# A change to a kernel

A Trainium2 kernel in raw Bass. Each change is traced through the code before it is run; then its result is given, and at the end why.

## The inputs

From the reference program:

~~~python
D_MODEL = 1024
BATCH = 1
SEQ = 2048
DEPTH = 1
CHUNK = 64
RET_HEADS = 4
RET_DK = 128
RET_DV = 128
GDN_HEADS = 4
GDN_DK = 128
GDN_DV = 128
CONV_WIDTH = 4
D_FF = 4 * D_MODEL
ROPE_BASE = 10000.0
NORM_EPS = 1e-6
RET_QK_W = RET_HEADS * RET_DK
RET_W = RET_HEADS * RET_DV
GDN_QK_W = GDN_HEADS * GDN_DK
GDN_W = GDN_HEADS * GDN_DV
MIX_W = RET_W + GDN_W
CONV_CH = 2 * GDN_QK_W + GDN_W
D_IN = 2 * RET_QK_W + 2 * RET_W + 2 * GDN_QK_W + 2 * GDN_W + 2 * GDN_HEADS
N_MOD = 6
kernel_name = "hybrid_retention_gdn_adaln_block"
_drawn_inputs = setup_inputs
def setup_inputs(seed: int = 0) -> dict:
    key = jax.random.key(seed)
    ks = jax.random.split(key, 20)
    f32 = jnp.float32
    nrm = lambda k, shape, s: jax.random.normal(k, shape, f32) * s
    dt = jnp.exp(jax.random.uniform(ks[7], (DEPTH, GDN_HEADS), f32, np.log(1e-3), np.log(1e-1)))
    return {
        "x": nrm(ks[0], (BATCH, SEQ, D_MODEL), 1.0),
        "c": nrm(ks[1], (BATCH, D_MODEL), 1.0),
        "ada_w": nrm(ks[2], (DEPTH, D_MODEL, N_MOD * D_MODEL), 0.5 * D_MODEL ** -0.5),
        "ada_b": nrm(ks[3], (DEPTH, N_MOD * D_MODEL), 0.02),
        "norm_mix_w": 1.0 + nrm(ks[4], (DEPTH, D_MODEL), 0.02),
        "w_in": nrm(ks[5], (DEPTH, D_MODEL, D_IN), D_MODEL ** -0.5),
        "conv_w": nrm(ks[6], (DEPTH, CONV_WIDTH, CONV_CH), CONV_WIDTH ** -0.5),
        "a_log": jnp.log(jax.random.uniform(ks[8], (DEPTH, GDN_HEADS), f32, 1.0, 16.0)),
        "dt_bias": dt + jnp.log(-jnp.expm1(-dt)),
        "ret_norm_w": 1.0 + nrm(ks[9], (DEPTH, RET_W), 0.02),
        "gdn_norm_w": 1.0 + nrm(ks[10], (DEPTH, GDN_DV), 0.02),
        "w_out": nrm(ks[11], (DEPTH, MIX_W, D_MODEL), MIX_W ** -0.5),
        "norm_mlp_w": 1.0 + nrm(ks[12], (DEPTH, D_MODEL), 0.02),
        "w_ff1": nrm(ks[13], (DEPTH, D_MODEL, D_FF), D_MODEL ** -0.5),
        "w_ff2": nrm(ks[14], (DEPTH, D_FF, D_MODEL), D_FF ** -0.5),
        "norm_final_w": 1.0 + nrm(ks[15], (D_MODEL,), 0.02),
    }
def setup_inputs(seed=0):
    import zlib
    import numpy as np
    out = dict(_drawn_inputs(seed))
    spreads = {}
    factors = {'norm_mix_w': 8.0,
     'a_log': 2.884,
     'ret_norm_w': 28.47,
     'gdn_norm_w': 27.304,
     'norm_mlp_w': 21.592,
     'norm_final_w': 7.884}
    for name, (base, spread) in spreads.items():
        noise = np.random.default_rng([zlib.crc32(name.encode()), seed]).standard_normal(out[name].shape)
        drawn = base * np.exp(spread * noise) if base else spread * noise
        out[name] = __import__('jax').numpy.asarray(drawn.astype(out[name].dtype))
    for name, factor in factors.items():
        out[name] = (out[name] * factor).astype(out[name].dtype)
    return out
~~~

## The kernel

This version passes the check below. Parts that the changes do not touch are left out, as marked.

~~~python
from contextlib import ExitStack
import numpy as np
import concourse.bass as bass
from concourse import mybir
ACT = mybir.ActivationFunctionType
ALU = mybir.AluOpType
AX = mybir.AxisListType
F32 = mybir.dt.float32
F32R = mybir.dt.float32r
P = 128
D = 1024
SEQ = 2048
NT = 512
NB = SEQ // NT
KT = D // P
HEADS = 4
SUB = NT // P
# ... lines 18 to 22 left out
HIST = TAPS - 1
UNIT = 8
GK, GQ, GV, RK, RQ, RV, RG, GZ = range(UNIT)
# ... lines 26 to 32 stand in the diff
PAR = PAR_MASK + P
# ... lines 34 to 42 stand in the diff
unit_start conv_steps tanh_k tanh_q tanh_v tanh_rg tanh_gz y_k y_q y_v y_rg y_gz
swap_k swap_q rot_cos_k rot_sin_k rot_cos_q rot_sin_q rot_k rot_q
gstrict d_out gc_out d_exp gc_exp d_mask beta_d
# ... lines 46 to 53 left out
def build(nc, xT, w_all, w_gate, ada_w, c_col, ada_b, norms, par, masks, cos, sin, gate_par, out):
    ctx = ExitStack()
    with ctx:
        def sb(name, shape, dt=F32):
            return ctx.enter_context(nc.sbuf_tensor(name, shape, dt))
        S = {n: ctx.enter_context(nc.semaphore(n)) for n in SEMAPHORES}
        hT = sb("hT", [P, 2, KT, NT], F32R)
        mT = sb("mT", [P, 2, KT, NT], F32R)
        w2 = sb("w2", [P, 2, HALVES, 4 * P], F32R)
        raw = sb("raw", [P, NRAW, KT * P])
        x1 = sb("x1", [P, KT, NT])
# ... lines 65 to 67 left out
        mixing = sb("mixing", [P, 16, NT])
# ... lines 69 to 71 left out
        pg = sb("pg", [P, 3, HIST + NT])
        pr = sb("pr", [P, 5, NT])
        gts = sb("gts", [P, 2, NT])
# ... lines 75 to 80 stand in the diff
        para = sb("para", [P, HEADS, PAR])
        cur = sb("cur", [P, PAR])
        gb = sb("gb", [P, HEADS, 2 * SUB])
# ... lines 84 to 91 left out
        wg = sb("wg", [P, KT, 8])
        wgs = sb("wgs", [P, 2, KT, 8], F32R)
        ident, ones, upper, strict = (consts[:, i, :] for i in range(4))
        mod = ab[:, 0:48]
        A1, B1, GA, A2, B2, GM, WF = (ab[:, 48 + i * KT:48 + (i + 1) * KT] for i in range(7))
        ccol = ab[:, 104:112]
        adab = ab[:, 112:160]
        nrm = small[:, 0:24]
# ... lines 100 to 111 left out
        scol = small[:, 208:216]
        stmp = small[:, 216:224]
        acc = ctx.enter_context(nc.psum_tensor("acc", [P, 2, 512], F32))
        pm = ctx.enter_context(nc.psum_tensor("pm", [P, 6, 512], F32))
        bA, bB, bC, bD_, bE, bF = (pm[:, i, :] for i in range(6))
# ... lines 117 to 119 left out
        def by_sub(ap):
            return ap.rearrange("p (t c) -> p t c", t=SUB)
        def over_tokens(col4):
            return col4.unsqueeze(2).to_broadcast([P, SUB, P])
        def over_subs(m):
            return m.unsqueeze(1).to_broadcast([P, SUB, P])
        sqrow, dg = th, swp
        def tile_of(b, phase_tile):
            return UNIT + TILES_PER_BLOCK * b + phase_tile
        def proj_of(b, u):
            return UNIT + HEADS * UNIT * b + UNIT * u
        OUT0 = HEADS * UNIT
        FF0 = OUT0 + KT
        def norm_no(b, which):
# ... lines 134 to 149 stand in the diff
            e.dma_start(ab[:, 112:160], ada_b).then_inc(S["mod_par_in"], 16)
            e.dma_start(nrm, norms).then_inc(S["mod_par_in"], 16)
# ... lines 152 to 173 stand in the diff
                        load(quarter_of(b, 0) + q, i, q * 4 + i)
            for i in range(2):
                load(quarter_of(NB, 0), i, i)
        @block.tensor
        def _(e):
            def step(q, i, half, k, x, bank, first, last):
                local = 2 * i + half
                if k == 0:
                    e.wait_ge(S["w_lo"], 8 * q + local + 1)
                slot = local % HALVES
                whi = w2[:, 0, slot, k * P:(k + 1) * P]
                wlo = w2[:, 1, slot, k * P:(k + 1) * P]
                e.matmul(bank, whi, x[:, 0, :], start=first, stop=False)
                e.matmul(bank, whi, x[:, 1, :], start=False, stop=False)
                m = e.matmul(bank, wlo, x[:, 0, :], start=False, stop=last)
# ... lines 189 to 195 stand in the diff
                e.wait_ge(S["diag_ready"], n + 1)
                e.matmul(bA, ones, dg, start=True, stop=True).then_inc(S["row_ready"], 1)
            def gate_columns(m, hn):
                e.wait_ge(S["h_lo"], KT * (hn + 1))
                for t in range(SUB):
                    o = bB[:, 32 + 8 * t:40 + 8 * t]
                    for k in range(KT):
                        hi, lo = hT[:, 0, k, t * P:(t + 1) * P], hT[:, 1, k, t * P:(t + 1) * P]
                        e.matmul(o, hi, wgs[:, 0, k, :], start=k == 0, stop=False)
                        e.matmul(o, hi, wgs[:, 1, k, :], start=False, stop=False)
                        mm = e.matmul(o, lo, wgs[:, 0, k, :], start=False, stop=k == KT - 1)
                mm.then_inc(S["gate_out"], 1)
            def four(bank, lhs, rhs):
                for t in range(SUB):
                    m = e.matmul(sub(bank, t), sub(lhs, t), sub(rhs, t), start=True, stop=True)
                return m
            def turn(bank, x):
# ... lines 213 to 225 stand in the diff
                        e.wait_ge(S["gstrict"], n + 1)
                        for t in range(SUB):
                            m = e.matmul(sub(bA, t), sub(gs, t), upper, start=True, stop=True)
# ... lines 229 to 304 left out
                    if s in range(47, 63, 4):
                        t = (s - 47) // 4
                        e.wait_ge(S["r_ready"], SUB * n + t + 1)
                        e.matmul(sub(bE, t), sub(U, t), rv_[:, 0, :], start=True, stop=True).then_inc(S["tr_out"], 1)
                    if s in range(49, 65, 4):
                        t = (s - 49) // 4
                        e.wait_ge(S["vnew_ready"], SUB * n + t + 1)
                        if t == 0:
                            e.wait_ge(S["kd_ready"], n + 1)
# ... lines 314 to 329 stand in the diff
            for s in range(UNIT * KT):
                i, k = s // KT, s % KT
# ... lines 332 to 346 stand in the diff
                for j in range(KT):
                    if j >= 2:
                        e.wait_ge(S["out_evac"], KT * b + j - 1)
# ... lines 350 to 355 stand in the diff
                        if i >= 2 or after == "ff1":
                            e.wait_ge(S["ff1_evac"], NG * FFG * b + FFG * g + i - 1)
                        elif after == "ff2":
                            e.wait_ge(S["ff2_evac"], 2 * NG * FFG * b + 2 * FFG * (g - 1) - 1 + i)
                        else:
                            e.wait_ge(S["out_evac"], KT * (b + 1))
                        for k in range(KT):
                            if after == "out" and i == 0:
                                e.wait_ge(S["h_lo"], KT * (2 + 2 * b) + k + 1)
                            step(q, i, k // 4, k % 4, mT[:, :, k, :], acc[:, i % 2, :], k == 0, k == KT - 1)
                def ff2(q, g, par, after):
                    e.wait_ge(S["hid_lo"], NG * FFG * b + FFG * (g + 1))
                    for o in range(2 * FFG):
                        if o >= 2 or after == "ff2":
                            e.wait_ge(S["ff2_evac"], 2 * NG * FFG * b + 2 * FFG * g + o - 1)
                        else:
                            e.wait_ge(S["ff1_evac"], NG * FFG * b + FFG * (g + 2) - 1 + o)
                        for k in range(FFG):
                            step(q, o // 2, o % 2, k, hid[:, par, :, k, :], acc[:, o % 2, :], k == 0, k == FFG - 1)
                ffq = quarter_of(b, FF0)
# ... lines 376 to 378 left out
                with e.Fori(0, ff_pairs) as r:
                    ff1(ffq + 3 + 4 * r, 2 * r + 2, 0, "ff2")
                    ff2(ffq + 4 + 4 * r, 2 * r + 1, 1, "ff1")
                    ff1(ffq + 5 + 4 * r, 2 * r + 3, 1, "ff2")
                    ff2(ffq + 6 + 4 * r, 2 * r + 2, 0, "ff1")
                ff2(ffq + 2 * NG - 1, NG - 1, 1, "ff2")
                stats(norm_no(b, 2))
        @block.scalar
# ... lines 387 to 405 stand in the diff
                    e.wait_ge(S["xn_ready"], KT * hn + j + 1)
                    if j >= 2:
                        e.wait_ge(S["h_lo"], KT * hn + j - 1)
                    e.activation(io[:, 2 + j % 2, :], io[:, j % 2, :], ACT.Identity, scale=A[:, j:j + 1],
                                 bias=B[:, j:j + 1]).then_inc(S["hf_ready"], 1)
                    e.wait_ge(S["hf_ready"], KT * hn + j + 1)
                    e.activation(dst[:, 0, j, :], io[:, 2 + j % 2, :], ACT.Copy).then_inc(S["h_hi"], 1)
            def gate_exps(m):
                e.wait_ge(S["gate_steps"], GSTEPS * m + 3)
                e.activation(gu, gu, ACT.Exp, scale=-1.0).then_inc(S["gate_exp"], 1)
                e.activation(gbt, gbt, ACT.Exp, scale=-1.0).then_inc(S["gate_exp"], 1)
            def evac(n, q, i):
                e.wait_ge(S["w_used"], 8 * q + 2 * i + 2)
                if n is not None:
# ... lines 420 to 425 left out
                        e.wait_ge(S["rt_out"], n + 1)
                    else:
                        e.wait_ge(S["y_rg"] if i == RG else S["y_gz"], n + 1)
                dst = pg[:, i, HIST:HIST + NT] if i < 3 else pr[:, i - 3, :]
                e.activation(dst, acc[:, i % 2, :], ACT.Copy).then_inc(S["proj_evac"], 1)
            def unit(b, n, q, pt):
                e.wait_ge(S["w_used"], 8 * quarter_of(b, 0))
                for s in range(UNIT * KT):
                    if s % 4 == 0:
                        hi(q, s // 4 + 3)
                    if s % 8 == 0 and s:
                        evac(n, q, s // 8 - 1)
                    if s == 1:
                        e.wait_ge(S["proj_evac"], pt)
                        e.wait_ge(S["ro_steps"], 6 * n)
                        e.activation(swp[0:64, :], pr[64:128, 0, :], ACT.Copy).then_inc(S["swap_k"], 1)
                        e.activation(swp[64:128, :], pr[0:64, 0, :], ACT.Copy).then_inc(S["swap_k"], 1)
                    if s == 2:
                        e.wait_ge(S["conv_steps"], 12 * n + 4)
                        e.activation(th, yk, ACT.Tanh, scale=0.5).then_inc(S["tanh_k"], 1)
                    if s == 4:
                        e.wait_ge(S["d_out"], n + 1)
                        e.activation(Dm, bA, ACT.Exp).then_inc(S["d_exp"], 1)
# ... lines 449 to 487 left out
                    if s in range(47, 63, 4):
# ... lines 489 to 492 left out
                        e.activation(rv_[:, 1, :], sub(bE, t), ACT.Copy,
                                     scale=cgb[:, SUB + t:SUB + t + 1]).then_inc(S["vnew_ready"], 1)
                evac(n, q, UNIT - 1)
                e.wait_ge(S["go_steps"], 6 * n + 2)
                e.activation(sqk, og, ACT.Square).then_inc(S["gsq"], 1)
            e.wait_ge(S["mod_par_in"], 64)
            e.activation(scol, ccol, ACT.Exp, scale=-1.0).then_inc(S["silu_c"], 1)
            e.activation(negA, gpar[:, 0:4], ACT.Exp).then_inc(S["silu_c"], 1)
            e.wait_ge(S["const_in"], 32)
            e.activation(wgs[:, 0, :, :], wg[:, :, :], ACT.Copy).then_inc(S["wg_split"], 1)
# ... lines 503 to 536 stand in the diff
                        f = NG * FFG * b + FFG * g + i
                        hi(q, 2 * i + 3)
                        hi(q, 2 * i + 4)
                        e.wait_ge(S["w_used"], 8 * q + 2 * i + 2)
                        if i >= 2:
                            e.wait_ge(S["ff1_evac"], f - 1)
                        e.activation(io[:, i % 2, :], acc[:, i % 2, :], ACT.Relu).then_inc(S["ff1_relu"], 1)
                        if i == 0:
                            e.wait_ge(S["w_used"], 8 * q)
                        e.wait_ge(S["ff1_evac"], f + 1)
                        e.activation(hid[:, par, 0, i, :], io[:, 2 + i % 2, :], ACT.Copy).then_inc(S["hid_hi"], 1)
                def ff2(q):
                    for i in range(FFG):
                        hi(q, 2 * i + 3)
                        hi(q, 2 * i + 4)
                ffq = quarter_of(b, FF0)
                ff1(ffq, 0, 0)
                ff1(ffq + 1, 1, 1)
                ff2(ffq + 2)
                with e.Fori(0, ff_pairs) as r:
                    ff1(ffq + 3 + 4 * r, 2 * r + 2, 0)
# ... lines 558 to 566 stand in the diff
            for q in OSEM:
                e.wait_ge(q, 32 * NB)
        @block.vector
        def _(e):
            one = 1.0
            def row_of(n):
                e.wait_ge(S["colsum_ready"], n + 1)
                e.tensor_scalar(ms, bB[:, 0:2 * SUB:2], 1.0 / D, EPS, ALU.mult, ALU.add).then_inc(S["ms_ready"], 1)
# ... lines 575 to 594 stand in the diff
                    ins.then_inc(S["gate_steps"], 1)
                    done[0] += 1
# ... lines 597 to 632 left out
            def unit_start(b, u, n):
                e.wait_ge(S["gates_done"], b + 1)
                e.wait_ge(S["proj_evac"], proj_of(b, u))
                e.wait_ge(S["state_kept"], 2 * n)
                e.wait_ge(S["mix_g"], 3 * n)
                e.tensor_scalar(cur[:, :], para[:, u, :], one, None, ALU.mult).then_inc(S["unit_start"], 1)
                e.tensor_scalar(cgb[:, :], gb[:, u, :], one, None, ALU.mult).then_inc(S["unit_start"], 1)
                e.tensor_scalar(Sr[:, :], states[:, 0, u, :], one, None, ALU.mult).then_inc(S["unit_start"], 1)
                e.tensor_scalar(Sg[:, :], states[:, 1, u, :], one, None, ALU.mult).then_inc(S["unit_start"], 1)
                h3 = hist[:, u, :].rearrange("p (a c) -> p a c", a=3)
                e.tensor_scalar(pg[:, :, 0:HIST], h3, one, None, ALU.mult).then_inc(S["unit_start"], 1)
                e.wait_ge(S["unit_start"], 6 * n + 5)
                e.tensor_scalar(h3, pg[:, :, NT:NT + HIST], one, None, ALU.mult).then_inc(S["unit_start"], 1)
                e.wait_ge(S["unit_start"], 6 * n + 6)
# ... lines 647 to 655 left out
            def rotate(n, i, swap, sin_, cos_, done):
# ... lines 657 to 660 left out
                e.tensor_tensor(rot[:, i, :], rot[:, i, :], swp, ALU.add).then_inc(done, 1)
            def mixed(n, sem, bank, w, gate, y, dst):
                e.scalar_tensor_tensor(out=y, in0=bank, scalar=w, in1=gate, op0=ALU.mult, op1=ALU.mult).then_inc(sem, 1)
                e.wait_ge(sem, 3 * n + 1)
# ... lines 665 to 672 stand in the diff
                        conv(n, GK, yk)
                    if s == 2:
# ... lines 675 to 793 left out
            e.memset(mhalf, -0.5).then_inc(S["host_consts"], 1)
            e.memset(states[:, :, :, :], 0.0).then_inc(S["host_consts"], 1)
            e.memset(hist[:, :, :], 0.0).then_inc(S["host_consts"], 1)
            e.wait_ge(S["silu_c"], 2)
            e.wait_ge(S["mod_par_in"], 64)
            e.tensor_scalar(negA, negA, -1.0, None, ALU.mult).then_inc(S["silu_v"], 1)
            e.tensor_scalar(scol, scol, one, None, ALU.add).then_inc(S["silu_v"], 1)
            e.wait_ge(S["silu_v"], 2)
            e.reciprocal(scol, scol).then_inc(S["silu_v"], 1)
# ... lines 803 to 853 stand in the diff
                        e.wait_ge(S["ff1_relu"], f + 1)
# ... lines 855 to 867 stand in the diff
                ff2(ffq + 2, 0)
                with e.Fori(0, ff_pairs) as r:
                    ff1(2 * r + 2)
# ... lines 871 to 878 stand in the diff
                    if j >= 4:
                        e.wait_ge(OSEM[j % 4], 16 * (2 * b + 1))
                    e.scalar_tensor_tensor(out=io[:, j % 4, :], in0=x1[:, j, :], scalar=WF[:, j:j + 1], in1=bA,
                                           op0=ALU.mult, op1=ALU.mult).then_inc(S["o_ready"], 1)
        @block.gpsimd
        def _(e):
# ... lines 885 to 891 stand in the diff
                e.tensor_tensor(rstd, ms, mhalf[:, 0:4], ALU.pow).then_inc(S["rstd_ready"], 1)
            def low_parts(hn, dst):
                for j in range(KT):
                    e.wait_ge(S["h_hi"], KT * hn + j + 1)
                    e.tensor_tensor(dst[:, 1, j, :], io[:, 2 + j % 2, :], dst[:, 0, j, :].bitcast(F32),
                                    ALU.subtract).then_inc(S["h_lo"], 1)
            def unit(b, n, q):
                e.wait_ge(S["w_used"], 8 * quarter_of(b, 0))
                for s in range(UNIT * KT):
                    if s % 4 == 0:
                        lo(q, s // 4 + 3)
                    if s == 0:
                        e.wait_ge(S["unit_start"], 6 * n + 6)
                        e.tensor_tensor(by_sub(gs), over_subs(strict), over_tokens(cgb[:, 0:SUB]), ALU.mult).then_inc(S["gstrict"], 1)
                        e.wait_ge(S["cs_in"], 32 + 32 * b)
                        e.tensor_tensor(rot[:, 0, :], pr[:, 0, :], cs[:, 0, :], ALU.mult).then_inc(S["rot_cos_k"], 1)
                    if s == 2:
                        e.tensor_tensor(rot[:, 1, :], pr[:, 1, :], cs[:, 0, :], ALU.mult).then_inc(S["rot_cos_q"], 1)
                    if s == 5:
                        e.wait_ge(S["d_exp"], n + 1)
                        e.tensor_tensor(by_sub(Dm), by_sub(Dm), over_subs(upper), ALU.mult).then_inc(S["d_mask"], 1)
                    if s == 7:
                        e.wait_ge(S["d_mask"], n + 1)
                        e.tensor_tensor(by_sub(bD), by_sub(Dm), over_tokens(cgb[:, SUB:2 * SUB]), ALU.mult).then_inc(S["beta_d"], 1)
                    if s == 12:
                        e.wait_ge(S["ss_steps"], 3 * n + 3)
                        e.tensor_tensor(nkq, ss, mhalf, ALU.pow).then_inc(S["nk_ready"], 1)
                    if s == 17:
                        e.wait_ge(S["lt_ready"], n + 1)
                        e.tensor_tensor(by_sub(Lm), by_sub(LT), over_subs(lmask[:, 0, :]), ALU.mult).then_inc(S["lvl_mask"], 1)
                    if 18 <= s <= 38 and s % 4 == 2:
                        l = (s - 18) // 4 + 1
                        if l == 1:
                            e.wait_ge(S["u_first"], n + 1)
                        else:
                            e.wait_ge(S["x_out"], (LEVELS - 1) * n + l - 1)
                        e.tensor_tensor(by_sub(Lm), by_sub(LT), over_subs(lmask[:, l, :]), ALU.mult).then_inc(S["lvl_mask"], 1)
                    if s == 33:
                        e.wait_ge(S["ro_steps"], 6 * n + 5)
                        e.tensor_tensor(rrs, rva, mhalf[:, 0:4], ALU.pow).then_inc(S["rpow"], 1)
                    if s == 41:
                        e.wait_ge(S["kt_out"], n + 1)
                        e.wait_ge(S["gc_exp"], n + 1)
                        e.tensor_tensor(by_sub(knat), by_sub(knat), over_tokens(eg[:, 4:8]), ALU.mult).then_inc(S["kd_ready"], 1)
                e.wait_ge(S["gvar"], n + 1)
                e.tensor_tensor(grs, gtm, mhalf[:, 0:4], ALU.pow).then_inc(S["gpow"], 1)
            e.wait_ge(S["const_in"], 48)
            e.wait_ge(S["host_consts"], 3)
            for h in range(3):
                lo(0, h)
            rms_power(0)
            low_parts(0, hT)
            for i in range(UNIT):
# ... lines 945 to 953 stand in the diff
                    lo(quarter_of(b, OUT0), j + 3)
                rms_power(norm_no(b, 1))
                low_parts(2 + 2 * b, mT)
                def ff1(q, g, par):
                    for i in range(FFG):
                        lo(q, 2 * i + 3)
                        lo(q, 2 * i + 4)
                        e.wait_ge(S["hid_hi"], NG * FFG * b + FFG * g + i + 1)
                        e.tensor_tensor(hid[:, par, 1, i, :], io[:, 2 + i % 2, :], hid[:, par, 0, i, :].bitcast(F32),
                                        ALU.subtract).then_inc(S["hid_lo"], 1)
                def ff2(q):
                    for i in range(2 * FFG):
                        lo(q, i + 3)
                ffq = quarter_of(b, FF0)
# ... lines 968 to 977 left out
def constants():
    r = np.arange(P)
    f = np.float32
    masks = np.zeros((P, 4 + LEVELS, P), f)
# ... lines 982 to 1005 left out
def layout(x, c, ada_w, ada_b, norm_mix_w, w_in, conv_w, a_log, dt_bias, ret_norm_w, gdn_norm_w, w_out,
           norm_mlp_w, w_ff1, w_ff2, norm_final_w):
    masks, cos, sin, par = constants()
# ... lines 1009 to 1012 left out
    w_in, w_out, w1, w2 = w_in[0], w_out[0], w_ff1[0], w_ff2[0]
    first = {RQ: 0, RK: 512, RV: 1024, RG: 1536, GQ: 2048, GK: 2560, GV: 3072, GZ: 3584}
    stream = []
    for u in (1, 2, 3, 0):
        for i in range(UNIT):
            at = first[i] + u * P
# ... lines 1019 to 1021 left out
    def ff1(g):
        for i in range(FFG):
            at = (g * FFG + i) * P
            stream.append(tile(w1[:, at:at + P]))
    def ff2(g):
        rows = w2[g * FFG * P:(g + 1) * FFG * P].reshape(FFG, P, KT, P)
        for i in range(FFG):
            part = rows[:, :, 2 * i:2 * i + 2, :]
            stream.append(part.transpose(1, 2, 0, 3).reshape(P, KT * P))
# ... lines 1031 to 1038 left out
        for slot, which in ((GK, 1), (GQ, 0), (GV, 2)):
# ... lines 1040 to 1071 left out
~~~

## The check

Each version is built for the chip and then run in the instruction-level simulator with its race detector on. The run must end, and the outputs must be finite and agree with the reference within bounds. A version can fail by a data race, a semaphore race, a deadlock, NaN or inf, wrong values, a read of memory that it has not written, or a refusal by the build. The simulator fills memory that was never written with NaN and refuses most reads of bytes that still belong to an earlier tile.

## Change 1, to the kernel above

~~~diff
--- before.py
+++ after.py
@@ -26,7 +26,7 @@
 FFG = 4
 NG = FF // P // FFG
 TILES_PER_BLOCK = HEADS * UNIT + KT + NG * 2 * FFG
-NRAW = 4
+NRAW = 2
 HALVES = 4
 LEVELS = 7
 PAR_MASK = 32
@@ -34,9 +34,9 @@
 (C_RETW, C_GDNW, C_QDEC, C_KDEC, C_SDEC) = range(12, 17)
 SEMAPHORES = """
 const_in cs_in par_in mod_par_in host_consts
-raw0 raw1 raw2 raw3 w_hi w_lo w_used
-ada0 ada1 ada2 silu_c ada_sums mod_cols mod_ready
-sq_ready sq_added colsum_ready ms_ready rstd_ready diag_ready row_ready xn_ready
+raw0 raw1 w_hi w_lo w_used
+ada0 ada1 ada2 ada3 silu_c ada_sums mod_cols mod_ready
+sq_ready sq_added colsum_ready ms_ready rstd_ready diag_ready row_ready row_kept xn_ready
 hf_ready h_hi h_lo
 wg_split gate_out gate_steps gate_exp
 proj_evac out_evac ff1_relu ff1_evac hid_hi hid_lo ff2_evac
@@ -75,6 +75,7 @@
         rot = sb("rot", [P, 2, NT])
         rs = sb("rs", [P, 3, NT])
         io = sb("io", [P, 4, NT])
+        row1 = sb("row1", [P, NT])
         cs = sb("cs", [P, 2, NT])
         consts = sb("consts", [P, 4, P])
         lmask = sb("lmask", [P, LEVELS, P])
@@ -134,16 +135,19 @@
             return 1 + 3 * b + which
         OUT0 = HEADS * UNIT
         FF0 = OUT0 + KT
-        RAWSEM = (S["raw0"], S["raw1"], S["raw2"], S["raw3"])
-        ADASEM = (S["ada0"], S["ada1"], S["ada2"])
+        RAWSEM = (S["raw0"], S["raw1"])
+        ADASEM = (S["ada0"], S["ada1"], S["ada2"], S["ada3"])
+        ada_at = [k % 4 for k in range(KT)] + [k % 3 for k in range(2 * KT)]
+        ada_turn = [ada_at[:k].count(ada_at[k]) for k in range(3 * KT)]
         OSEM = (S["o_dma0"], S["o_dma1"], S["o_dma2"], S["o_dma3"])
         GSTEPS = 19
         ff_pairs = NG // 2 - 1
         def quarter_of(b, t):
             return (UNIT + t) // 4 + (TILES_PER_BLOCK // 4) * b
         def ada_slot(k):
-            return mixing[:, 4 * (k % 3):4 * (k % 3) + 4, :].rearrange("p a n -> p (a n)")
-        ada_acc = mixing[:, 12:16, :].rearrange("p a n -> p (a n)")
+            at = 4 * ada_at[k]
+            return mixing[:, at:at + 4, :].rearrange("p a n -> p (a n)")
+        ada_acc = [x.rearrange("p a n -> p (a n)") for x in (io[:, :, :], x1[:, 0:4, :], x1[:, 4:8, :])]
         @block.sync
         def _(e):
             e.dma_start(ab[:, 104:112], c_col).then_inc(S["mod_par_in"], 16)
@@ -152,22 +156,28 @@
             e.dma_start(gpar, gate_par).then_inc(S["mod_par_in"], 16)
             e.dma_start(consts[:, :, :], masks[:, 0:4, :]).then_inc(S["const_in"], 16)
             e.dma_start(wg[:, :, :], w_gate).then_inc(S["const_in"], 16)
+            def load(q, i, index, wait=True):
+                if wait:
+                    e.wait_ge(S["w_lo"], 8 * q + 2 * (i - NRAW) + 2)
+                e.dma_start(raw[:, i % NRAW, :], w_all[index]).then_inc(RAWSEM[i % NRAW], 16)
             for k in range(3 * KT):
-                if k >= 3:
-                    e.wait_ge(S["ada_sums"], k - 2)
-                e.dma_start(ada_slot(k), ada_w[k // KT, k % KT]).then_inc(ADASEM[k % 3], 16)
+                if ada_turn[k]:
+                    before = max(j for j in range(k) if ada_at[j] == ada_at[k])
+                    e.wait_ge(S["ada_sums"], before + 1)
+                e.dma_start(ada_slot(k), ada_w[k // KT, k % KT]).then_inc(ADASEM[ada_at[k]], 16)
                 if k == 3:
+                    load(0, 0, (HEADS - 1) * UNIT, wait=False)
+                    load(0, 1, (HEADS - 1) * UNIT + 1, wait=False)
                     e.dma_start(x1[:, :, :], xT[0]).then_inc(S["x1_in"], 16)
                     e.dma_start(lmask[:, :, :], masks[:, 4:4 + LEVELS, :]).then_inc(S["const_in"], 16)
                     e.dma_start(para[:, :, :], par).then_inc(S["par_in"], 16)
                     e.dma_start(cs[:, 0, :], cos[0]).then_inc(S["cs_in"], 16)
                     e.dma_start(cs[:, 1, :], sin[0]).then_inc(S["cs_in"], 16)
-            def load(q, i, index, wait=True):
-                if wait:
-                    e.wait_ge(S["w_lo"], 8 * q + 2 * i + 2 - 8)
-                e.dma_start(raw[:, i, :], w_all[index]).then_inc(RAWSEM[i], 16)
-            for i in range(UNIT):
-                load(i // 4, i % 4, (HEADS - 1) * UNIT + i, wait=i >= 4)
+                if k in (14, 17, 20, 23):
+                    i = 2 + (k - 14) // 3
+                    load(i // 4, i % 4, (HEADS - 1) * UNIT + i)
+            for i in range(6, UNIT):
+                load(i // 4, i % 4, (HEADS - 1) * UNIT + i)
             with e.Fori(0, NB) as b:
                 with e.Fori(0, TILES_PER_BLOCK // 4) as q:
                     for i in range(4):
@@ -189,7 +199,6 @@
                 return m.then_inc(S["w_used"], 1) if k == 3 else m
             def stats(n):
                 e.wait_ge(S["sq_added"], (KT - 1) * (n + 1))
-                e.wait_ge(S["x1_in"], 16)
                 for t in range(SUB):
                     m = e.matmul(bB[:, 2 * t:2 * t + 2], sub(sqrow, t), ones[:, 0:2], start=True, stop=True)
                 m.then_inc(S["colsum_ready"], 1)
@@ -213,13 +222,15 @@
                 for t in range(SUB):
                     m = e.transpose(sub(bank, t), sub(x, t), ident)
                 return m
-            def unit(b, u, n, q, pt):
+            def unit(b, u, n, q, pt, new_h=False):
                 e.wait_ge(S["proj_evac"], pt)
                 e.wait_ge(S["ff2_evac"], 2 * NG * FFG * b)
                 for s in range(UNIT * KT):
                     i, k = s // KT, s % KT
                     if k == 0 and i >= 2:
                         e.wait_ge(S["proj_evac"], pt + i - 1)
+                    if new_h and i == 0:
+                        e.wait_ge(S["h_lo"], KT * (1 + 2 * b) + k + 1)
                     step(q + i // 4, i % 4, k // 4, k % 4, hT[:, :, k, :], acc[:, i % 2, :],
                              k == 0, k == KT - 1)
                     if s == 3:
@@ -314,16 +325,19 @@
                             e.wait_ge(S["ro_steps"], 6 * n + 6)
                         e.matmul(sub(bD_, t), sub(knat, t), rv_[:, 1, :], start=True, stop=True).then_inc(S["upd_out"], 1)
                         e.matmul(sub(bA, t), sub(attn, t), rv_[:, 1, :], start=True, stop=True).then_inc(S["o2_out"], 1)
+                if new_h:
+                    e.wait_ge(S["r_ready"], SUB * (n + 1))
+                    gate_columns(b + 1, 1 + 2 * b)
                 e.wait_ge(S["go_steps"], 6 * n + 6)
                 turn(bE, og).then_inc(S["go_t"], 1)
             e.wait_ge(S["const_in"], 32)
-            for g in range(3):
+            def mod_columns(g, bank):
                 e.wait_ge(S["ada_sums"], KT * (g + 1))
                 for j in range(16):
-                    m = e.matmul(bA[:, 2 * (16 * g + j):2 * (16 * g + j) + 2], ada_acc[:, j * P:(j + 1) * P],
+                    m = e.matmul(bank[:, 2 * (16 * g + j):2 * (16 * g + j) + 2], ada_acc[g][:, j * P:(j + 1) * P],
                                  ones[:, 0:2], start=True, stop=True)
                 m.then_inc(S["mod_cols"], 1)
-            e.wait_ge(S["mod_ready"], 1)
+            mod_columns(0, bC)
             stats(0)
             e.wait_ge(S["wg_split"], 2)
             gate_columns(0, 0)
@@ -332,15 +346,20 @@
                 if k == 0 and i >= 2:
                     e.wait_ge(S["proj_evac"], i - 1)
                 step(i // 4, i % 4, k // 4, k % 4, hT[:, :, k, :], acc[:, i % 2, :], k == 0, k == KT - 1)
+            mod_columns(1, bC)
+            mod_columns(2, bC)
+            e.wait_ge(S["mod_ready"], 2)
             e.wait_ge(S["par_in"], 16)
             e.wait_ge(S["const_in"], 48)
             with e.Fori(0, NB) as b:
-                with e.Fori(0, HEADS - 1) as u:
+                with e.Fori(0, HEADS - 2) as u:
                     unit(b, u, b * HEADS + u, quarter_of(b, 0) + u * (UNIT // 4), proj_of(b, u))
-                e.wait_ge(S["mix_g"], 3 * (HEADS * b + HEADS - 1))
+                e.wait_ge(S["mix_g"], 3 * (HEADS * b + HEADS - 2))
                 stats(norm_no(b, 0))
-                gate_columns(b + 1, 1 + 2 * b)
-                unit(b, HEADS - 1, b * HEADS + HEADS - 1, quarter_of(b, (HEADS - 1) * UNIT), proj_of(b, HEADS - 1))
+                e.wait_ge(S["row_kept"], b + 1)
+                unit(b, HEADS - 2, b * HEADS + HEADS - 2, quarter_of(b, (HEADS - 2) * UNIT), proj_of(b, HEADS - 2))
+                unit(b, HEADS - 1, b * HEADS + HEADS - 1, quarter_of(b, (HEADS - 1) * UNIT), proj_of(b, HEADS - 1),
+                     new_h=True)
                 e.wait_ge(S["mix_r"], 3 * HEADS * (b + 1))
                 e.wait_ge(S["mix_g"], 3 * HEADS * (b + 1))
                 e.wait_ge(S["proj_evac"], proj_of(b, HEADS))
@@ -350,6 +369,7 @@
                     for k in range(KT):
                         step(quarter_of(b, OUT0) + j // 4, j % 4, k // 4, k % 4, mT[:, :, k, :],
                                  acc[:, j % 2, :], k == 0, k == KT - 1)
+                e.wait_ge(S["gates_done"], b + 2)
                 stats(norm_no(b, 1))
                 def ff1(q, g, par, after):
                     for i in range(FFG):
@@ -387,19 +407,19 @@
         def _(e):
             def hi(q, local):
                 tile = local // 2
-                e.wait_ge(RAWSEM[tile % 4], 16 * (q + tile // 4 + 1))
+                e.wait_ge(RAWSEM[tile % NRAW], 16 * (2 * q + tile // NRAW + 1))
                 if not isinstance(q, int) or 8 * q + local >= HALVES:
                     e.wait_ge(S["w_used"], 8 * q + local - HALVES + 1)
-                e.activation(w2[:, 0, local % HALVES, :], raw[:, tile % 4, local % 2 * NT:(local % 2 + 1) * NT],
+                e.activation(w2[:, 0, local % HALVES, :], raw[:, tile % NRAW, local % 2 * NT:(local % 2 + 1) * NT],
                              ACT.Copy).then_inc(S["w_hi"], 1)
-            def squares(n, b):
+            def io_written(b):
                 for q in OSEM:
                     e.wait_ge(q, 32 * b)
-                for j in range(KT):
-                    if j >= 3:
-                        e.wait_ge(S["sq_added"], (KT - 1) * n + j - 2)
-                    dst = sqrow if j == 0 else io[:, j % 2, :]
-                    e.activation(dst, x1[:, j, :], ACT.Square).then_inc(S["sq_ready"], 1)
+            def square(n, j):
+                if j >= 3:
+                    e.wait_ge(S["sq_added"], (KT - 1) * n + j - 2)
+                dst = sqrow if j == 0 else io[:, j % 2, :]
+                e.activation(dst, x1[:, j, :], ACT.Square).then_inc(S["sq_ready"], 1)
             def modulated(hn, dst, A, B, used, count):
                 e.wait_ge(used, count)
                 for j in range(KT):
@@ -503,34 +523,43 @@
             for h in range(3):
                 hi(0, h)
             e.wait_ge(S["x1_in"], 16)
-            e.wait_ge(S["mod_ready"], 1)
-            squares(0, 0)
+            e.wait_ge(S["mod_cols"], 1)
+            for j in range(KT):
+                square(0, j)
             modulated(0, hT, A1, B1, S["mod_ready"], 1)
-            gate_exps(0)
             for i in range(UNIT):
                 hi(0, 2 * i + 3)
                 hi(0, 2 * i + 4)
                 evac(None, 0, i)
+                if i == 0:
+                    gate_exps(0)
             with e.Fori(0, NB) as b:
                 e.wait_ge(S["o_ready"], KT * b)
+                e.wait_ge(S["mod_cols"], 3)
                 e.dma_start(x1[:, :, :], xT[(b + 1) % NB]).then_inc(S["x1_in"], 16)
-                with e.Fori(0, HEADS - 1) as u:
+                with e.Fori(0, HEADS - 2) as u:
                     unit(b, b * HEADS + u, quarter_of(b, 0) + u * (UNIT // 4), proj_of(b, u))
                 e.wait_ge(S["x1_in"], 32 + 32 * b)
-                squares(norm_no(b, 0), b)
+                io_written(b)
+                for j in range(KT):
+                    square(norm_no(b, 0), j)
+                unit(b, b * HEADS + HEADS - 2, quarter_of(b, (HEADS - 2) * UNIT), proj_of(b, HEADS - 2))
                 modulated(1 + 2 * b, hT, A1, B1, S["w_used"], 8 * quarter_of(b, (HEADS - 1) * UNIT))
                 e.wait_ge(S["xn_ready"], KT * (2 + 2 * b))
                 e.dma_start(x1[:, :, :], xT[b]).then_inc(S["x1_in"], 16)
+                unit(b, b * HEADS + HEADS - 1, quarter_of(b, (HEADS - 1) * UNIT), proj_of(b, HEADS - 1))
                 gate_exps(b + 1)
-                unit(b, b * HEADS + HEADS - 1, quarter_of(b, (HEADS - 1) * UNIT), proj_of(b, HEADS - 1))
                 e.wait_ge(S["rot_q"], HEADS * (b + 1))
                 e.dma_start(cs[:, 0, :], cos[(b + 1) % NB]).then_inc(S["cs_in"], 16)
                 e.dma_start(cs[:, 1, :], sin[(b + 1) % NB]).then_inc(S["cs_in"], 16)
                 for j in range(KT):
                     hi(quarter_of(b, OUT0), 2 * j + 3)
+                    if j:
+                        e.wait_ge(S["out_evac"], KT * b + j)
+                        square(norm_no(b, 1), j - 1)
                     hi(quarter_of(b, OUT0), 2 * j + 4)
                 e.wait_ge(S["out_evac"], KT * (b + 1))
-                squares(norm_no(b, 1), b)
+                square(norm_no(b, 1), KT - 1)
                 modulated(2 + 2 * b, mT, A2, B2, S["w_used"], 8 * quarter_of(b, FF0))
                 def ff1(q, g, par):
                     for i in range(FFG):
@@ -558,9 +587,13 @@
                     ff2(ffq + 4 + 4 * r)
                     ff1(ffq + 5 + 4 * r, 2 * r + 3, 1)
                     ff2(ffq + 6 + 4 * r)
-                ff2(ffq + 2 * NG - 1)
+                for o in range(KT):
+                    hi(ffq + 2 * NG - 1, o + 3)
+                    if o:
+                        e.wait_ge(S["ff2_evac"], 2 * NG * FFG * (b + 1) - KT + o)
+                        square(norm_no(b, 2), o - 1)
                 e.wait_ge(S["ff2_evac"], 2 * NG * FFG * (b + 1))
-                squares(norm_no(b, 2), b)
+                square(norm_no(b, 2), KT - 1)
                 for j in range(KT):
                     e.wait_ge(S["o_ready"], KT * b + j + 1)
                     e.dma_start(out[b, :, j, :], io[:, j % 4, :]).then_inc(OSEM[j % 4], 16)
@@ -575,20 +608,17 @@
                 e.wait_ge(S["rstd_ready"], n + 1)
                 e.tensor_tensor(by_sub(dg), over_subs(ident), over_tokens(rstd), ALU.mult).then_inc(S["diag_ready"], 1)
                 e.wait_ge(S["row_ready"], n + 1)
-            def sum_squares(n):
-                for j in range(1, KT):
-                    e.wait_ge(S["sq_ready"], KT * n + j + 1)
-                    if j > 1:
-                        e.wait_ge(S["sq_added"], (KT - 1) * n + j - 1)
-                    e.tensor_tensor(sqrow, sqrow, io[:, j % 2, :], ALU.add).then_inc(S["sq_added"], 1)
-            def normed(n, hn):
-                sum_squares(n)
-                row_of(n)
+            def add_square(n, j):
+                e.wait_ge(S["sq_ready"], KT * n + j + 1)
+                if j > 1:
+                    e.wait_ge(S["sq_added"], (KT - 1) * n + j - 1)
+                e.tensor_tensor(sqrow, sqrow, io[:, j % 2, :], ALU.add).then_inc(S["sq_added"], 1)
+            def normed(n, hn, row):
                 e.wait_ge(S["sq_added"], (KT - 1) * (n + 1))
                 for j in range(KT):
                     if j >= 2:
                         e.wait_ge(S["hf_ready"], KT * hn + j - 1)
-                    e.tensor_tensor(io[:, j % 2, :], x1[:, j, :], bA, ALU.mult).then_inc(S["xn_ready"], 1)
+                    e.tensor_tensor(io[:, j % 2, :], x1[:, j, :], row, ALU.mult).then_inc(S["xn_ready"], 1)
             def gates(m):
                 done = [0]
                 def go(ins):
@@ -665,8 +695,7 @@
                 e.tensor_scalar(dst(0), y, one, None, ALU.mult).then_inc(sem, 1)
                 e.wait_ge(sem, 3 * n + 2)
                 e.tensor_tensor(dst(1), y, dst(0).bitcast(F32), ALU.subtract).then_inc(sem, 1)
-            def unit(b, u, n, first):
-                first()
+            def unit(b, u, n):
                 for s in range(UNIT * KT):
                     if s == 0:
                         e.wait_ge(S["cs_in"], 32 + 32 * b)
@@ -803,51 +832,74 @@
             e.wait_ge(S["silu_v"], 3)
             e.tensor_tensor(scol, scol, ccol, ALU.mult).then_inc(S["silu_v"], 1)
             e.wait_ge(S["silu_v"], 4)
-            for k in range(3 * KT):
-                j = k % KT
-                e.wait_ge(ADASEM[k % 3], 16 * (k // 3 + 1))
-                if j == 0:
-                    if k:
-                        e.wait_ge(S["mod_cols"], k // KT)
-                    ins = e.tensor_scalar(ada_acc, ada_slot(k), scol[:, 0:1], None, ALU.mult)
-                else:
-                    e.wait_ge(S["ada_sums"], k)
-                    ins = e.scalar_tensor_tensor(out=ada_acc, in0=ada_slot(k), scalar=scol[:, j:j + 1], in1=ada_acc,
-                                                 op0=ALU.mult, op1=ALU.add)
-                ins.then_inc(S["ada_sums"], 1)
-            e.wait_ge(S["mod_cols"], 3)
-            e.tensor_tensor(mod, bA[:, 0:96:2], adab, ALU.add).then_inc(S["mod_steps"], 1)
+            def ada_sum(g):
+                for j in range(KT):
+                    k = KT * g + j
+                    e.wait_ge(ADASEM[ada_at[k]], 16 * (ada_turn[k] + 1))
+                    if j == 0:
+                        ins = e.tensor_scalar(ada_acc[g], ada_slot(k), scol[:, 0:1], None, ALU.mult)
+                    else:
+                        e.wait_ge(S["ada_sums"], k)
+                        ins = e.scalar_tensor_tensor(out=ada_acc[g], in0=ada_slot(k), scalar=scol[:, j:j + 1],
+                                                     in1=ada_acc[g], op0=ALU.mult, op1=ALU.add)
+                    ins.then_inc(S["ada_sums"], 1)
+            ada_sum(0)
+            e.wait_ge(S["mod_cols"], 1)
+            e.tensor_tensor(mod[:, 0:16], bC[:, 0:32:2], adab[:, 0:16], ALU.add).then_inc(S["mod_steps"], 1)
             e.wait_ge(S["mod_steps"], 1)
             e.tensor_copy(B1, mod[:, 0:8]).then_inc(S["mod_steps"], 1)
+            e.scalar_tensor_tensor(out=A1, in0=mod[:, 8:16], scalar=one, in1=nrm[:, 0:8], op0=ALU.add,
+                                   op1=ALU.mult).then_inc(S["mod_steps"], 1)
+            e.wait_ge(S["mod_steps"], 3)
+            e.wait_ge(S["host_consts"], 3)
+            e.wait_ge(S["wg_split"], 1)
+            e.tensor_tensor(wgs[:, 1, :, :], wg[:, :, :], wgs[:, 0, :, :].bitcast(F32), ALU.subtract).then_inc(S["wg_split"], 1)
+            e.sem_inc(S["mod_ready"], 1)
+            e.wait_ge(S["x1_in"], 16)
+            for j in range(1, KT):
+                add_square(0, j)
+            row_of(0)
+            normed(0, 0, bA)
+            e.wait_ge(S["xn_ready"], KT)
+            gates(0)
+            ada_sum(1)
+            ada_sum(2)
+            e.wait_ge(S["mod_cols"], 3)
+            e.tensor_tensor(mod[:, 16:48], bC[:, 32:96:2], adab[:, 16:48], ALU.add).then_inc(S["mod_steps"], 1)
+            e.wait_ge(S["mod_steps"], 4)
             e.tensor_copy(GA, mod[:, 16:24]).then_inc(S["mod_steps"], 1)
             e.tensor_copy(B2, mod[:, 24:32]).then_inc(S["mod_steps"], 1)
             e.tensor_copy(GM, mod[:, 40:48]).then_inc(S["mod_steps"], 1)
             e.tensor_copy(WF, nrm[:, 16:24]).then_inc(S["mod_steps"], 1)
-            e.scalar_tensor_tensor(out=A1, in0=mod[:, 8:16], scalar=one, in1=nrm[:, 0:8], op0=ALU.add,
-                                   op1=ALU.mult).then_inc(S["mod_steps"], 1)
             e.scalar_tensor_tensor(out=A2, in0=mod[:, 32:40], scalar=one, in1=nrm[:, 8:16], op0=ALU.add,
                                    op1=ALU.mult).then_inc(S["mod_steps"], 1)
-            e.wait_ge(S["mod_steps"], 8)
-            e.wait_ge(S["host_consts"], 3)
-            e.wait_ge(S["wg_split"], 1)
-            e.tensor_tensor(wgs[:, 1, :, :], wg[:, :, :], wgs[:, 0, :, :].bitcast(F32), ALU.subtract).then_inc(S["wg_split"], 1)
+            e.wait_ge(S["mod_steps"], 9)
             e.sem_inc(S["mod_ready"], 1)
-            normed(0, 0)
-            gates(0)
             with e.Fori(0, NB) as b:
-                with e.Fori(0, HEADS - 1) as u:
-                    unit(b, u, b * HEADS + u, lambda: unit_start(b, u, b * HEADS + u))
-                def last_start():
-                    unit_start(b, HEADS - 1, b * HEADS + HEADS - 1)
-                    normed(norm_no(b, 0), 1 + 2 * b)
-                    gates(b + 1)
-                unit(b, HEADS - 1, b * HEADS + HEADS - 1, last_start)
+                with e.Fori(0, HEADS - 2) as u:
+                    unit_start(b, u, b * HEADS + u)
+                    unit(b, u, b * HEADS + u)
+                for j in range(1, KT):
+                    add_square(norm_no(b, 0), j)
+                row_of(norm_no(b, 0))
+                e.tensor_copy(row1[:, :], bA).then_inc(S["row_kept"], 1)
+                unit_start(b, HEADS - 2, b * HEADS + HEADS - 2)
+                unit(b, HEADS - 2, b * HEADS + HEADS - 2)
+                unit_start(b, HEADS - 1, b * HEADS + HEADS - 1)
+                e.wait_ge(S["row_kept"], b + 1)
+                normed(norm_no(b, 0), 1 + 2 * b, row1[:, :])
+                unit(b, HEADS - 1, b * HEADS + HEADS - 1)
+                gates(b + 1)
                 e.wait_ge(S["x1_in"], 48 + 32 * b)
                 for j in range(KT):
                     e.wait_ge(S["w_used"], 8 * quarter_of(b, OUT0) + 2 * j + 2)
                     e.scalar_tensor_tensor(out=x1[:, j, :], in0=acc[:, j % 2, :], scalar=GA[:, j:j + 1],
                                            in1=x1[:, j, :], op0=ALU.mult, op1=ALU.add).then_inc(S["out_evac"], 1)
-                normed(norm_no(b, 1), 2 + 2 * b)
+                    if j >= 2:
+                        add_square(norm_no(b, 1), j - 1)
+                add_square(norm_no(b, 1), KT - 1)
+                row_of(norm_no(b, 1))
+                normed(norm_no(b, 1), 2 + 2 * b, bA)
                 def ff1(g):
                     for i in range(FFG):
                         f = NG * FFG * b + FFG * g + i
@@ -855,13 +907,15 @@
                         e.wait_ge(S["hid_lo"], f - 1 if i >= 2 else NG * FFG * b + FFG * g)
                         e.scalar_tensor_tensor(out=io[:, 2 + i % 2, :], in0=acc[:, i % 2, :], scalar=0.0,
                                                in1=io[:, i % 2, :], op0=ALU.max, op1=ALU.mult).then_inc(S["ff1_evac"], 1)
-                def ff2(q, g):
+                def ff2(q, g, squares=False):
                     for o in range(2 * FFG):
                         f = 2 * NG * FFG * b + 2 * FFG * g + o
                         e.wait_ge(S["w_used"], 8 * q + o + 1)
                         e.wait_ge(S["ff2_evac"], f)
                         e.scalar_tensor_tensor(out=x1[:, o, :], in0=acc[:, o % 2, :], scalar=GM[:, o:o + 1],
                                                in1=x1[:, o, :], op0=ALU.mult, op1=ALU.add).then_inc(S["ff2_evac"], 1)
+                        if squares and o >= 2:
+                            add_square(norm_no(b, 2), o - 1)
                 ffq = quarter_of(b, FF0)
                 ff1(0)
                 ff1(1)
@@ -871,8 +925,8 @@
                     ff2(ffq + 4 + 4 * r, 2 * r + 1)
                     ff1(2 * r + 3)
                     ff2(ffq + 6 + 4 * r, 2 * r + 2)
-                ff2(ffq + 2 * NG - 1, NG - 1)
-                sum_squares(norm_no(b, 2))
+                ff2(ffq + 2 * NG - 1, NG - 1, squares=True)
+                add_square(norm_no(b, 2), KT - 1)
                 row_of(norm_no(b, 2))
                 e.wait_ge(S["sq_added"], (KT - 1) * (norm_no(b, 2) + 1))
                 for j in range(KT):
@@ -885,7 +939,7 @@
             def lo(q, local):
                 tile = local // 2
                 e.wait_ge(S["w_hi"], 8 * q + local + 1)
-                e.tensor_tensor(w2[:, 1, local % HALVES, :], raw[:, tile % 4, local % 2 * NT:(local % 2 + 1) * NT],
+                e.tensor_tensor(w2[:, 1, local % HALVES, :], raw[:, tile % NRAW, local % 2 * NT:(local % 2 + 1) * NT],
                                 w2[:, 0, local % HALVES, :].bitcast(F32), ALU.subtract).then_inc(S["w_lo"], 1)
             def rms_power(n):
                 e.wait_ge(S["ms_ready"], n + 1)
@@ -945,9 +999,10 @@
                 lo(0, 2 * i + 3)
                 lo(0, 2 * i + 4)
             with e.Fori(0, NB) as b:
-                with e.Fori(0, HEADS - 1) as u:
+                with e.Fori(0, HEADS - 2) as u:
                     unit(b, b * HEADS + u, quarter_of(b, 0) + u * (UNIT // 4))
                 rms_power(norm_no(b, 0))
+                unit(b, b * HEADS + HEADS - 2, quarter_of(b, (HEADS - 2) * UNIT))
                 low_parts(1 + 2 * b, hT)
                 unit(b, b * HEADS + HEADS - 1, quarter_of(b, (HEADS - 1) * UNIT))
                 for j in range(2 * KT):
~~~

### Trace

1. Hunks, in order.
- NRAW goes from 4 to 2. `raw` shrinks to [P, 2, 1024]. Semaphores raw2 and raw3 go; ada3 and row_kept are added.
- `row1` [P, 512] is added.
- `ada_at` and `ada_turn` are added. `ada_slot` spreads over `mixing`. `ada_acc` becomes three views: `io`, x1[0:4] and x1[4:8].
- Sync: the first weight loads move into the ada loop, at k==3 and k in (14, 17, 20, 23). `load` uses i % 2.
- Tensor: `stats` loses its x1_in wait. `mod_columns` writes bC. `new_h` paces unit 3 by h_lo. Gate columns move into the end of unit 3, behind its steps and before its last transpose. `stats(norm_no(b, 0))` moves before unit 2.
- Scalar: `hi` has new raw counts. `squares` is split. `gate_exps(0)` moves into the first projection loop, after `evac` at i == 0. Squares are interleaved with out and ff2.
- Vector: `ada_sum(g)` is split around `normed(0)` and `gates(0)`. `mod_ready` is raised twice. `row1` is copied from bA. Unit 2 is split off.
- GpSimd: `lo` uses tile % NRAW. Unit 2 is split off.

2. Space. `raw` loses 2 × 1024 × 4 = 8192 bytes per partition and `row1` adds 2048, so the total falls by 6144 bytes. This closes.

3. ada slots. `ada_at` is 0,1,2,3,0,1,2,3 for k = 0..7, then 0,1,2 repeating for k = 8..23. The waits are k=4: ada_sums ≥ 1; k=7: ≥ 4; k=8 (slot 0, before=4): ≥ 5; k=9: ≥ 6; k=10: ≥ 7; k=11 (slot 0, before=8): ≥ 9; k=12: ≥ 10; k=13: ≥ 11; k=14 (before=11): ≥ 12; k=23: ≥ 21. Each slot has its own semaphore, and every reload follows the reader of the previous load, so no two DMAs in flight share a count. `ada_turn[8]` is 2, so the reader waits for 48, which is the third load on slot 0. This closes.

4. `ada_acc`. Group 0 sums into `io`. Scalar's squares write `io` only after mod_cols ≥ 1, which the last matmul over `ada_acc[0]` raises. Groups 1 and 2 overwrite x1. Vector first runs `normed(0, 0, bA)` and waits xn_ready ≥ 8, and the squares have read x1 by then because sq_added is full. The reload of x1 in block 0 waits `e.wait_ge(S["mod_cols"], 3)`. This closes.

5. bC at start. `mod_columns(0, bC)` writes columns 0..31 and vector reads them after mod_cols ≥ 1. Groups 1 and 2 write columns 32..95 of that bank later, and each is a single start-and-stop matmul, so cleared bits do no harm. Vector's first read is over before h_lo, which the tensor queue has waited for. This closes.

6. Weight loads at the start. At k==3 sync issues tiles 0 and 1: `load(0, 0, ..., wait=False)` and `load(0, 1, ..., wait=False)`, giving raw0 = 16 and raw1 = 16. The next is tile 2, at k==14, from `i = 2 + (k - 14) // 3`. It sits behind the ada DMAs k = 4..14 in sync's program. Sync therefore has to pass ada_sums ≥ 9 at k=11 and ≥ 12 at k=14 before tile 2 is even issued. Does anything needed for ada_sums 9 depend on tile 2?

7. What ada_sums = 9 needs. It is the first instruction of `ada_sum(1)`. Vector's order is `ada_sum(0)`, the mod steps, `add_square(0, j)`, `row_of(0)`, `normed(0, 0, bA)`, `e.wait_ge(S["xn_ready"], KT)`, `gates(0)`, `ada_sum(1)`. So all of `gates(0)` precedes it. The engine executes its own stream in order and a semaphore wait holds what follows.

8. What `gates(0)` needs. Its body is mostly left out. Scalar's `gate_exps(m)` waits `S["gate_steps"], GSTEPS * m + 3`, applies Exp in place to `gu` and `gbt`, and raises gate_exp twice. With GSTEPS = 19, the exps fall between vector's step 3 and its later steps. The remaining steps consume those exponentials, and gate_exp is the semaphore meant for that. `gates(0)` can therefore finish only after scalar has run `gate_exps(0)`; the wait itself is in the omitted lines.

9. Where scalar reaches `gate_exps(0)`. Before the loop, `for h in range(3): hi(0, h)` covers tiles 0, 0 and 1, which are loaded. The squares and `modulated(0, ...)` follow and can run: x1 was loaded at k==3, and mod_ready ≥ 1 is raised before `normed`. Then at i = 0 come `hi(0, 3)`, `hi(0, 4)`, `evac(None, 0, 0)`, and only then `if i == 0: gate_exps(0)`.
- `hi(0, 3)`: tile 1, raw1 ≥ 16 × (0 + 0 + 1) = 16. It is met. There is no w_used wait, since 8 * q + local is 3, below HALVES.
- `hi(0, 4)`: tile = 4 // 2 = 2 and tile % 2 = 0, so it waits raw0 ≥ 16 × (0 + 2 // 2 + 1) = 32. Only tiles 0 and 2 bring raw0 to 32. Tile 2 has not been issued.

10. The cycle, written out.
- Scalar at `hi(0, 4)` waits raw0 ≥ 32, which comes from tile 2.
- Sync waits ada_sums ≥ 9 at k = 11, ahead of tile 2's load at k = 14.
- Vector is in `gates(0)`, needing gate_exp from scalar, ahead of the ninth ada sum.
Is there another source of raw0? The only increments are in `load`, all issued by sync. Could sync be past k=11 earlier? `ada_sum(0)` stops ada_sums at 8, so no. Could the exps be issued elsewhere? The printed calls are this one and `gate_exps(b + 1)` inside the block loop, which is later. The cycle does not depend on timing. Before the change, `gate_exps(0)` preceded the loop and every ada sum preceded `normed(0)`, so no such ring existed.

11. State at the stop. Tensor finishes `gate_columns(0, 0)` and the projection steps for tiles 0 and 1 (locals 0..3), then waits w_lo ≥ 5 for local 4, which also needs tile 2. GpSimd waits w_hi ≥ 5 in its `lo(0, 4)`. All five engines are stuck.

12. Remaining places, briefly. Steady raw counts: each quarter adds 2 loads per slot, so `16 * (2 * q + tile // NRAW + 1)` is right, and the load wait `8 * q + 2 * (i - 2) + 2` covers both halves of the tile two earlier. `row1` is rewritten in block b+1 after `normed` of block b on the same queue, with vector's own waits for later counts of `sq_added` in between. The row_kept wait on tensor protects bA before unit 2 reuses it. No earlier failure shows in the start phase.

13. Weighing. The startup ring of steps 6 to 10 is met before the first block and on every schedule; its one unseen link is vector's wait for gate_exp inside `gates`, which the passing code needs in order to read the exponentials safely. Nothing else found comes before it. The forecast is that the run stops in startup with scalar waiting on raw0, sync on ada_sums and vector on gate_exp.

Verdict before the run: it deadlocks (chance of passing: 4 in 100).

### Result

The version failed with a semaphore race.

~~~text
SemaphoreRace: SP (I-65) increments semaphore 100:const_in from 32 to 48 and is not ordered after Activation (I-3906)'s wait for it >= 32, which can be met by SP (I-56) (incremented it to 16), SP (I-57) (incremented it to 32) and also by SP (I-57) (incremented it to 32) and this update: on hardware the wait may pass after either.
~~~

## Trying a fix

The message: Activation's wait const_in >= 32 counts SP's `consts` and `wg` DMAs; the `lmask` DMA (32 to 48) is ordered after neither that wait nor those increments, so `wg` plus `lmask` could meet it without `consts`. Before, k == 3 first waited ada_sums >= 1; now `ada_turn[3]` is 0, so `if ada_turn[k]:` skips any wait. SP can wait for the 32 first; delaying other loads is unnecessary. Behind it stands the ring of steps 9 and 10: moving `gate_exps(0)` ahead of `hi(0, 4)` breaks it. An ordering is also missing before unit HEADS - 2: `dg` is `swp`, and scalar writes `swp` at s == 1 after waits on proj_evac and ro_steps only, unordered with `row_of` and the row matmul. Scalar needs row_kept >= b + 1.

~~~diff
--- before.py
+++ after.py
@@ -170,4 +170,5 @@
                     load(0, 1, (HEADS - 1) * UNIT + 1, wait=False)
                     e.dma_start(x1[:, :, :], xT[0]).then_inc(S["x1_in"], 16)
+                    e.wait_ge(S["const_in"], 32)
                     e.dma_start(lmask[:, :, :], masks[:, 4:4 + LEVELS, :]).then_inc(S["const_in"], 16)
                     e.dma_start(para[:, :, :], par).then_inc(S["par_in"], 16)
@@ -530,8 +531,8 @@
             for i in range(UNIT):
                 hi(0, 2 * i + 3)
+                if i == 0:
+                    gate_exps(0)
                 hi(0, 2 * i + 4)
                 evac(None, 0, i)
-                if i == 0:
-                    gate_exps(0)
             with e.Fori(0, NB) as b:
                 e.wait_ge(S["o_ready"], KT * b)
@@ -544,4 +545,5 @@
                 for j in range(KT):
                     square(norm_no(b, 0), j)
+                e.wait_ge(S["row_kept"], b + 1)
                 unit(b, b * HEADS + HEADS - 2, quarter_of(b, (HEADS - 2) * UNIT), proj_of(b, HEADS - 2))
                 modulated(1 + 2 * b, hT, A1, B1, S["w_used"], 8 * quarter_of(b, (HEADS - 1) * UNIT))
~~~

SP's own wait places the third const_in increment after the two that were counted; both DMAs are already issued, so it cannot block. `gate_exps(0)` now needs only tiles 0 and 1, so ada_sums can reach 9 and tile 2 can load. The row_kept wait needs stats, `rms_power` and `row_of`, all ahead of unit HEADS - 2 on their engines, so no new ring is seen. No space is added. Left-out lines in `gates` and `unit` remain the main risk. Chance of passing: 76 in 100.

The patched version failed with a data race.

~~~text
RaceCondition: Single-core race (core 0)
WRITE(mixing) without proper synchronization with prior op READ(hid) which is PE instruction #3481, but this WRITE is only synchronized with PE instructions through #3479.
Prior Instruction I-3769 :  PE Matmult out=[dt.float32@acc_set+512:[[1024, 128], [1, 512]]] in=[dt.float32r@hid_set+6144:[[8192, 128], [1, 512]], dt.float32r@w2_set+512:[[4096, 128], [1, 128]]] start_tensor_calc=False stop_tensor_calc=False tile_size=(128, 128) tile_position=(0, 0) 
Current Instruction I-5692 : ACT Activation wait:S[ff2_evac]>=R[Activation_tmp_5689] out=[dt.float32@mixing_set+6144:[[8192, 128], [1, 512]]] in=[dt.float32@x1_set:[[4096, 128], [1, 512]], 0, 1, 0] func=ActivationFunctionType.Square  update:S[sq_ready]++1
~~~

### A second try, on top of the first

The const_in race no longer shows and block 0 has gone past the startup ring; another fault of the change now shows. The write is scalar's square, x1 tile 0, into `mixing` offset 6144, slot 12, so `th`, named `sqrow`, lies there. The PE read is `hid` offset 6144 = 4096 + 2048: hid[:, 1, 1, 0, :], the low half of tile 0 with par 1. The message implies `hid` shares `mixing`'s memory. The last ff2 reads par 1 for all eight outputs, yet the change runs `square(norm_no(b, 2), 0)` after the first ff2_evac; formerly squares followed all eight. The running sum needs space that the last ff2 does not read. `row1` is free then: its kept row is last read by `normed` of norm 0. Waiting instead would undo the interleaving.

~~~diff
--- before.py
+++ after.py
@@ -125,5 +125,5 @@
         def over_subs(m):
             return m.unsqueeze(1).to_broadcast([P, SUB, P])
-        sqrow, dg = th, swp
+        sqrow, dg = row1[:, :], swp
         def tile_of(b, phase_tile):
             return UNIT + TILES_PER_BLOCK * b + phase_tile
~~~

All norms then sum in `row1`, with no added space. For norm 0 the row copy follows colsum_ready, so stats has read the sum first. Norm 1's square follows scalar's wait on xn_ready, after `normed` read the kept row; norm 2's follows norm 1's xn_ready; the next block's follows o_ready. No wait is added, so no new ring. Left-out aliases, or a left-out use of `sqrow`, remain the risk. Chance of passing: 84 in 100.

The patched version passed the check.

The patched version passed the check, though it was not run on a chip. The first run no longer stopped at `const_in`, and the second no longer stopped at `mixing`. The patch cures both faults. The `gate_exps(0)` and `row_kept` hunks were not tested alone; the ring rests on a wait inside the left-out `gates`. Given up: scalar's start of unit `HEADS - 2` alongside the row's computation, and `evac` before `gate_exps(0)`. SP's wait for `const_in` also holds every load that SP issues behind it, not `lmask` alone.

## Why change 1 failed

A wait for a count that DMAs raise by 16 each is sound only if each increment it did not count is ordered after the wait, or after the increments it counted. The checker applies this rule. The Trainium skill's DMA page supports it for the chip: DMAs complete independently, and one in flight on a shared semaphore can fill another's count. Before the change, the wait for `ada_sums` needed `silu_v`, hence both `silu_c` increments, and the first ada DMA, issued behind both counted ones. Which link the checker relied on is not shown.

If the count of `lmask` stands in for that of `wg`, scalar could split stale `wg`. Harm is possible there; no chip run shows it.

The second fault has its own rule: a buffer may be written only after the last read of its bytes under any name. Previously scalar waited for every `ff2_evac` of the block before its first square of `norm_no(b, 2)`, so the last `hid` reads were over. The lines that place `hid` and `th` are left out; the overlap is read from the message.

The trace in hindsight. Step 3's counts for the ada slots are right, but it checked only those slots. It never asked what the wait lost at `k == 3` had held back. Step 12 then said "No earlier failure shows in the start phase" without adding up `const_in`: three increments of 16 against scalar and tensor waits for 32. Step 13 built on that and forecast a deadlock as the first failure.

The ring of steps 6 to 10 is a likely further fault, not run to its end. The patched version lacks it: `gate_exps(0)` stands before `hi(0, 4)`.

Step 11 is wrong about Tensor. For tile 2 it first meets `e.wait_ge(S["proj_evac"], i - 1)`, a wait for 1 that scalar's unreached `evac` would meet, before any `w_lo` wait.

Step 12 also checked `row_kept` only for bA and missed that `dg` is `swp`; a race there is likely, but was not run alone. Step 1 noted that the squares are interleaved with ff2, yet no later step asked where `sqrow` lies. The first try missed that as well, and its run found it.

To carry over. When a change removes a wait ahead of a DMA, total the increments of every semaphore that the following DMAs raise. A wait below that total needs the later DMA ordered behind it or behind the increments it counts, or a semaphore of its own. When a change moves a write earlier, look up every name that shares its bytes.
